# A change to a kernel

A Trainium2 kernel in Tile. Each change is traced through the code before it is run; then its result is given, and at the end why.

## The inputs

From the reference program:

~~~python
D_MODEL = 1024
BATCH = 1
SEQ = 128
DEPTH = 2
DEC_BATCH = 1
DEC_SEQ = 512
PAST_LEN = 128
GRID_W = 64
POOL_WIDTH = 256
POOL_GROUPS = 4
POOL_WINDOWS = (2, 4, 8, 16)
POOL_GROUP_DIM = POOL_WIDTH // POOL_GROUPS
CONV_WIDTH = 256
CONV_TAPS = 31
N_HEADS = 8
N_KV_HEADS = 2
HEAD_DIM = 64
Q_GROUP = N_HEADS // N_KV_HEADS
ATTN_WIDTH = N_HEADS * HEAD_DIM
KV_WIDTH = N_KV_HEADS * HEAD_DIM
MIX_WIDTH = POOL_WIDTH + CONV_WIDTH + ATTN_WIDTH
ATTN_OFFSET = POOL_WIDTH + 2 * CONV_WIDTH
IN_WIDTH = ATTN_OFFSET + ATTN_WIDTH + 2 * KV_WIDTH
WINDOW = 128
BLOCK = 128
D_FF = 2816
N_MOD = 9
ROPE_THETA = 10000.0
EPS = 1e-6
NEG_INF = -1e30
kernel_name = 'hymba_pool_conv_swa_macaron_dit_step'
_drawn_inputs = setup_inputs
def setup_inputs(seed: int = 0) -> dict:
    key = jax.random.key(seed)
    ks = jax.random.split(key, 26)
    D = D_MODEL
    def nrm(k, shape, s):
        return jax.random.normal(k, shape, jnp.float32) * s
    cache_shape = (DEC_BATCH, DEPTH, PAST_LEN, N_KV_HEADS, HEAD_DIM)
    return {
        'x_prompt': nrm(ks[0], (BATCH, SEQ, D), 1.0),
        'x_sample': nrm(ks[1], (DEC_BATCH, DEC_SEQ, D), 1.0),
        'cache_k': nrm(ks[2], cache_shape, 1.0),
        'cache_v': nrm(ks[3], cache_shape, 1.0),
        'c': nrm(ks[4], (DEC_BATCH, D), 1.0),
        'c_ctx': nrm(ks[5], (D,), 1.0),
        'mod_w': nrm(ks[6], (DEPTH, D, N_MOD * D), 0.5 * D ** -0.5),
        'mod_b': nrm(ks[7], (DEPTH, N_MOD * D), 0.02),
        'norm_g': 1.0 + nrm(ks[8], (DEPTH, 3, D), 0.02),
        'ffn1_wi': nrm(ks[9], (DEPTH, D, 2 * D_FF), D ** -0.5),
        'ffn1_wo': nrm(ks[10], (DEPTH, D_FF, D), D_FF ** -0.5),
        'ffn2_wi': nrm(ks[11], (DEPTH, D, 2 * D_FF), D ** -0.5),
        'ffn2_wo': nrm(ks[12], (DEPTH, D_FF, D), D_FF ** -0.5),
        'w_in': nrm(ks[13], (DEPTH, D, IN_WIDTH), D ** -0.5),
        'w_out': nrm(ks[14], (DEPTH, MIX_WIDTH, D), MIX_WIDTH ** -0.5),
        'pool_w': nrm(ks[15], (DEPTH, POOL_GROUPS, POOL_GROUP_DIM, POOL_GROUP_DIM), POOL_GROUP_DIM ** -0.5),
        'pool_scale': 1.0 + nrm(ks[16], (DEPTH, POOL_WIDTH), 0.1),
        'conv_dw': nrm(ks[17], (DEPTH, CONV_TAPS, CONV_WIDTH), CONV_TAPS ** -0.5),
        'conv_b': nrm(ks[18], (DEPTH, CONV_WIDTH), 0.02),
        'conv_norm_g': 1.0 + nrm(ks[19], (DEPTH, CONV_WIDTH), 0.02),
        'conv_pw': nrm(ks[20], (DEPTH, CONV_WIDTH, CONV_WIDTH), CONV_WIDTH ** -0.5),
        'q_norm_g': 1.0 + nrm(ks[21], (DEPTH, HEAD_DIM), 0.02),
        'k_norm_g': 1.0 + nrm(ks[22], (DEPTH, HEAD_DIM), 0.02),
        'sink': nrm(ks[23], (DEPTH, N_HEADS), 0.5),
    }
def setup_inputs(seed=0):
    import zlib
    import numpy as np
    out = dict(_drawn_inputs(seed))
    spreads = {}
    factors = {'cache_k': 4.528,
     'cache_v': 3.638,
     'norm_g': 2.832,
     'pool_scale': 2.871,
     'conv_b': 8.0,
     'conv_norm_g': 8.0,
     'q_norm_g': 8.0,
     'k_norm_g': 3.324,
     'sink': 8.0}
    for name, (base, spread) in spreads.items():
        noise = np.random.default_rng([zlib.crc32(name.encode()), seed]).standard_normal(out[name].shape)
        drawn = base * np.exp(spread * noise) if base else spread * noise
        out[name] = __import__('jax').numpy.asarray(drawn.astype(out[name].dtype))
    for name, factor in factors.items():
        out[name] = (out[name] * factor).astype(out[name].dtype)
    return out
~~~

## The kernel

This version passes the check below. Parts that the changes do not touch are left out, as marked.

~~~python
from contextlib import ExitStack
import numpy as np
import concourse.bass as bass
import concourse.tile as tile
from concourse import mybir
from concourse._compat import with_exitstack
F32 = mybir.dt.float32
F32R = mybir.dt.float32r
I32 = mybir.dt.int32
AF = mybir.ActivationFunctionType
ALU = mybir.AluOpType
PSUM = bass.MemoryType.PSUM
P = 128
D = 1024
KD = D // P
NLAT = 512
NCTX = 128
T = NLAT + NCTX
HALF = T // 2
DEPTH = 2
DFF = 2816
NH = DFF // P
EPS = 1e-6
TAPS = 31
GRID_W = 64
SEG = ((0, NLAT, 0), (NLAT, T, 1))
GROUPS = ((0, 6), (6, 12), (12, 18), (18, 22))
CPAD = TAPS // 2
CLEN = CPAD + NLAT + CPAD + NCTX + CPAD
COUT = NLAT + CPAD + NCTX
PPAD = 8
PLEN = PPAD + NLAT + PPAD + NCTX + PPAD
TMP = 688
FILL = (1,) * 20
FILL_MODS = ((5, 7, 6, 8), (1,), (5, 7, 6, 8))
BANKS = {"a": 3, "s": 2, "t": 1, "o": 1, "x": 1}
POOL_TAPS = 30
CONV_AT = 19
TAP_PLAN = ((1,) * 10 + (2,) * 10, (3,) * 10 + (0,) * 10)
EARLY = (2, 4)
PLAN = (0, 1, 0, 1, 0, 1, 0, 1, 0, 1, 0, 1, 0, 1, 0, 1, 0, 1, 0, 1)
WINDOWS = ((0, 3, 3), (0, 4, 1), (1, 4, 1), (2, 3, 0))
LTILE = (0, 1, 3, 4)
C_COS, C_SIN, C_MASK, C_EDGE, C_ID, C_SEL, C_W = 0, 512, 1024, 1792, 1872, 2000, 2002
C_N = 2004
def shape_constants():
    c = np.zeros((P, C_N), np.float32)
    t = np.arange(NLAT)
    inv = (10000.0 ** (-np.arange(0, 32, 2, dtype=np.float32) / np.float32(32))).astype(np.float32)
    for p in range(P):
        d = p % 64
        pos = (t // GRID_W if d < 32 else t % GRID_W).astype(np.float32)
        ang = pos * inv[d % 16]
        c[p, C_COS:C_COS + NLAT] = np.cos(ang)
        c[p, C_SIN:C_SIN + NLAT] = np.sin(ang) * (-1.0 if d % 32 < 16 else 1.0)
    q = np.arange(P)[:, None]
    k = np.arange(P)[None, :]
    c[:, C_MASK + 128:C_MASK + 256] = np.where(k >= q, 0.0, -1e30)
    c[:, C_MASK + 512:C_MASK + 640] = np.where(k <= q, 0.0, -1e30)
# ... lines 60 to 76 left out
def backbone(ctx: ExitStack, tc: tile.TileContext, ins, consts, y_prompt, y_sample, out_k, out_v):
    nc = tc.nc
    V, A, G, PE = nc.vector, nc.scalar, nc.gpsimd, nc.tensor
    one = ctx.enter_context(tc.tile_pool(name="one", bufs=1))
    wpool = ctx.enter_context(tc.tile_pool(name="w", bufs=2))
    work = ctx.enter_context(tc.tile_pool(name="work", bufs=2))
    psum = ctx.enter_context(tc.tile_pool(name="psum", bufs=2, space=PSUM))
    pair_no = [0]
    recent = {}
    use = {"pairs": ("aa", "ss", "at")}
    def bank(name, tag="o"):
        return psum.tile([P, 512], F32, tag=tag, name=name, bufs=BANKS[tag])
    def bank_pair(name):
        tags = use["pairs"][pair_no[0] % len(use["pairs"])]
        pair_no[0] += 1
        return bank(name + "_a", tags[0]), bank(name + "_b", tags[1])
    def tmp(name, n=T, dt=F32):
        return work.tile([P, n], dt, tag="tmp", name=name, padded_shape=[P, TMP], bufs=7)
    def half(name, n=512):
        return work.tile([P, n], F32, tag="S", name=name, padded_shape=[P, 512], bufs=7)
    def act(shape, dt, name):
        return work.tile(shape, dt, tag="act", name=name, bufs=9)
    def small(name, n):
        return work.tile([P, n], F32, tag="small", name=name, padded_shape=[P, 16], bufs=24)
    X = one.tile([P, KD, T], F32, name="X")
    con = one.tile([P, C_N], F32, name="con")
    nc.scalar.dma_start(out=con[:, C_ID:C_N], in_=consts[:, C_ID:C_N])
    ident = con[:, C_ID:C_ID + P]
    sel = con[:, C_SEL:C_SEL + 2]
    ones = one.tile([P, P], F32, name="ones")
    V.memset(ones, 1.0)
    def transposed(rows, name, srcs, queue):
        t = tmp(name + "_r", P)
        for r0, src in srcs:
            n = src.shape[0]
            queue.dma_start(out=t[r0:r0 + n, 0:src.shape[1]], in_=src)
        ps = bank(name + "_ps")
        PE.transpose(ps[:, :rows], t[:rows, :], ident[:rows, :rows])
        o = one.tile([P, rows], F32, name=name)
        V.tensor_copy(o, ps[:, :rows])
        return o
    cT = transposed(16, "cT", [
        (0, ins["c"].rearrange("b (k p) -> (b k) p", p=P)),
        (8, ins["c_ctx"].rearrange("(k p) -> k p", p=P)),
    ], nc.sync)
    C = one.tile([P, KD, 32], F32, name="C")
    V.memset(C, 0.0)
    for i in range(2):
        A.activation(out=C[:, :, i], in_=cT[:, 8 * i:8 * i + 8], func=AF.Silu)
    def bias_of(l, queue):
        return transposed(72, f"mod_b{l}", [(0, ins["mod_b"][l].rearrange("(r p) -> r p", p=P))], queue)
    mod_b = [bias_of(0, nc.scalar)]
    vec = transposed(60, "vec", [
        (0, ins["norm_g"].rearrange("l j (k p) -> (l j k) p", p=P)),
        (48, ins["pool_scale"].rearrange("l (k p) -> (l k) p", p=P)),
        (52, ins["conv_b"].rearrange("l (k p) -> (l k) p", p=P)),
        (56, ins["conv_norm_g"].rearrange("l (k p) -> (l k) p", p=P)),
    ], nc.scalar)
    par = {}
    def late_parameters():
        nc.gpsimd.dma_start(out=con[:, 0:C_ID], in_=consts[:, 0:C_ID])
        mod_b.append(bias_of(1, nc.gpsimd))
        par["taps"] = transposed(DEPTH * TAPS * 2, "taps", [(0, ins["conv_dw"].rearrange("l t (k p) -> (l t k) p", p=P))], nc.gpsimd)
        qkg = one.tile([P, 4], F32, name="qkg")
        for i, nm in enumerate(("q_norm_g", "k_norm_g")):
            for h in range(2):
                nc.gpsimd.dma_start(out=qkg[64 * h:64 * h + 64, 2 * i:2 * i + 2], in_=ins[nm].rearrange("l d -> d l"))
        sink = one.tile([P, 16], F32, name="sink")
        nc.gpsimd.dma_start(out=sink, in_=ins["sink"].rearrange("l h -> (l h)").partition_broadcast(P))
        nsink = one.tile([P, 16], F32, name="nsink")
        V.tensor_scalar(out=nsink, in0=sink, scalar1=-1.0, scalar2=None, op0=ALU.mult)
        par.update(qkg=qkg, sink=sink, nsink=nsink)
    for i in range(5):
        xt = act([P, D], F32, f"xt{i}")
        src = ins["x_sample"][0, i * P:(i + 1) * P, :] if i < 4 else ins["x_prompt"][0]
        nc.sync.dma_start(out=xt, in_=src)
        for q in range(2):
            ps = bank(f"xT{i}{q}", "ast"[(2 * i + q) % 3])
            for kk in range(4):
                k = 4 * q + kk
                PE.transpose(ps[:, kk * P:(kk + 1) * P], xt[:, k * P:(k + 1) * P], ident)
            V.tensor_copy(out=X[:, 4 * q:4 * q + 4, i * P:(i + 1) * P], in_=ps.rearrange("p (k t) -> p k t", k=4))
    modv = [one.tile([P, 9, KD, 2], F32, name=f"modv{l}") for l in range(DEPTH)]
    def modulation(l, v):
        st = {}
        def step(t):
            if t == 0:
                st["ps"] = bank(f"mod_{l}_{v}", "x")
            ps = st["ps"]
            raw = wpool.tile([P, 2, D], F32, tag="raw", name=f"mw_{l}_{v}_{t}", bufs=3)
            nc.sync.dma_start(
                out=raw,
                in_=ins["mod_w"][l, 2 * t * P:(2 * t + 2) * P, v * D:(v + 1) * D].rearrange("(k p) f -> p k f", p=P),
            )
            for kk in range(2):
                k = 2 * t + kk
                w = raw[:, kk, :].rearrange("p (j g c) -> p j g c", g=4, c=32)
                for g in range(4):
                    PE.matmul(ps[32 * g:32 * g + 32, 0:256], C[:, k, :], w[:, :, g, :], start=(k == 0), stop=(k == KD - 1))
            if t < 3:
                return
            mt = half(f"modT_{l}_{v}", 256)
            V.transpose(out=mt, in_=ps[:, 0:256])
            b = mod_b[l][:, v * KD:(v + 1) * KD].unsqueeze(2).to_broadcast([P, KD, 2])
            V.tensor_tensor(out=modv[l][:, v], in0=mt.rearrange("p (j c) -> p j c", c=32)[:, :, 0:2], in1=b, op=ALU.add)
        return [lambda t=t: step(t) for t in range(4)]
    def mod_steps(l, vs):
        return [f for v in vs for f in modulation(l, v)]
    def asmall(name):
        return work.tile([P, 2], F32, tag="asmall", name=name, bufs=16)
    def scale_of(l, j):
        a = small(f"a_{l}_{j}", 16)
        o = (l * 3 + j) * KD
        g = vec[:, o:o + KD].unsqueeze(2).to_broadcast([P, KD, 2])
        av = a.rearrange("p (k c) -> p k c", c=2)
        V.scalar_tensor_tensor(out=av, in0=modv[l][:, 3 * j + 1], scalar=1.0, in1=g, op0=ALU.add, op1=ALU.mult)
        return av
    def rsqrt(v, n, name):
        y = small(name + "_y", n)
        V.tensor_scalar(out=y.bitcast(I32), in0=v.bitcast(I32), scalar1=-0.5, scalar2=1597463007.0, op0=ALU.mult, op1=ALU.add)
        for i in range(3):
            w = small(f"{name}_w{i}", n)
            V.tensor_tensor(out=w, in0=y, in1=y, op=ALU.mult)
            V.scalar_tensor_tensor(out=w, in0=w, scalar=-0.5, in1=v, op0=ALU.mult, op1=ALU.mult)
            y2 = small(f"{name}_y{i}", n)
            V.scalar_tensor_tensor(out=y2, in0=w, scalar=1.5, in1=y, op0=ALU.add, op1=ALU.mult)
            y = y2
        return y
    def rstd_diag(acc, n, name):
        ps = bank(name + "_ss")
        for i in range(5):
            PE.matmul(ps[:, i:i + 1], acc[:, i * P:(i + 1) * P], ones[:, 0:1], start=True, stop=True)
        v = small(name + "_v", 5)
        V.tensor_scalar(out=v, in0=ps[:, 0:5], scalar1=1.0 / n, scalar2=EPS, op0=ALU.mult, op1=ALU.add)
        y = rsqrt(v, 5, name)
        dg = tmp(name + "_dg")
        dv = dg.rearrange("p (i c) -> p i c", c=P)
        V.tensor_tensor(out=dv, in0=ident.unsqueeze(1).to_broadcast([P, 5, P]), in1=y.unsqueeze(2).to_broadcast([P, 5, P]), op=ALU.mult)
        return dg
    def rstd_spread(dg, name, R):
        if R is None:
            R = work.tile([P, T], F32, tag="R", name=name, bufs=1)
        pbs = bank_pair(name)
        for s in range(2):
            pb = pbs[s]
            PE.matmul(pb[:, :HALF], ones, dg[:, s * HALF:(s + 1) * HALF], start=True, stop=True)
            A.activation(out=R[:, s * HALF:(s + 1) * HALF], in_=pb[:, :HALF], func=AF.Copy)
        return R
    def rstd_later(acc, n, name):
        R = []
        def get():
            if not R:
                R.append(rstd_spread(rstd_diag(acc, n, name), name, None))
            return R[0]
        return get
    def raw_tile(src, nk, name):
        raw = wpool.tile([P, nk, 256], F32, tag="raw", name=name, padded_shape=[P, KD, 256], bufs=3)
        nc.sync.dma_start(out=raw, in_=src.rearrange("(k p) f -> p k f", p=P))
        return raw
    def split_w(raw, nk, c, name):
        wh = wpool.tile([P, nk, P], F32R, tag="wh", name=name + "_h", padded_shape=[P, KD, P])
        wl = wpool.tile([P, nk, P], F32R, tag="wl", name=name + "_l", padded_shape=[P, KD, P])
        src = raw[:, :, c * P:(c + 1) * P]
        recent["act"] = A.activation(out=wh, in_=src, func=AF.Copy)
        V.tensor_tensor(out=wl, in0=src, in1=wh.bitcast(F32), op=ALU.subtract)
        return wh, wl
    def half_product(w, moving, nk, ps, lo, n):
        wh, wl = w
        for k in range(nk):
            h, l = moving(k)
            for i, (ww, xx) in enumerate(((wh, h), (wh, l), (wl, h))):
                PE.matmul(ps[:, :n], ww[:, k, :], xx[:, lo:lo + n], start=(k == 0 and i == 0), stop=(k == nk - 1 and i == 2))
    def product(w, moving, nk, extra, name, order=None):
        wh, wl = w
        pa, pb = bank_pair(name)
        nb = HALF + extra
        order = order or range(nk)
        for k in order:
            h, l = moving(k)
            for i, (ww, xx) in enumerate(((wh, h), (wh, l), (wl, h))):
                for ps, lo, n in ((pa, 0, HALF), (pb, HALF, nb)):
                    PE.matmul(ps[:, :n], ww[:, k, :], xx[:, lo:lo + n], start=(k == order[0] and i == 0), stop=(k == order[-1] and i == 2))
        return pa, pb
    def new_xa(name):
        return (work.tile([P, KD, T + 2], F32R, tag="xa", name=name + "_h"), work.tile([P, KD, T + 2], F32R, tag="xa", name=name + "_l"))
    def shift_cols(xa, l, j):
        h, lo = xa
        sh = modv[l][:, 3 * j]
        A.activation(out=h[:, :, T:T + 2], in_=sh, func=AF.Copy)
        V.tensor_tensor(out=lo[:, :, T:T + 2], in0=sh, in1=h[:, :, T:T + 2].bitcast(F32), op=ALU.subtract)
    def xa_chunk(xa, a, k):
        h, lo = xa
        for s, e, c in SEG:
            A.activation(out=h[:, k, s:e], in_=X[:, k, s:e], func=AF.Copy, scale=a[:, k, c:c + 1])
        for s, e, c in SEG:
            V.scalar_tensor_tensor(out=lo[:, k, s:e], in0=X[:, k, s:e], scalar=a[:, k, c:c + 1], in1=h[:, k, s:e].bitcast(F32), op0=ALU.mult, op1=ALU.subtract)
    def sq_chunk(acc, k, name):
        if k == 0:
            A.activation(out=acc, in_=X[:, 0, :], func=AF.Square)
        else:
            s = tmp(name)
            A.activation(out=s, in_=X[:, k, :], func=AF.Square)
            G.tensor_tensor(out=acc, in0=acc, in1=s, op=ALU.add)
    def xa_moving(xa):
        return lambda k: (xa[0][:, k, :], xa[1][:, k, :])
    def scaled(pa, pb, R, name):
        R = R()
        t = tmp(name + "_t")
        b = small(name + "_b", 2)
        V.tensor_copy(b, pb[:, HALF:HALF + 2])
        V.tensor_tensor(out=t[:, :HALF], in0=pa[:, :HALF], in1=R[:, :HALF], op=ALU.mult)
        recent["dve"] = V.tensor_tensor(out=t[:, HALF:], in0=pb[:, :HALF], in1=R[:, HALF:], op=ALU.mult)
        return t, b
    def residual(pa, pb, m, gate):
        for ps, o, s, e, c in ((pa, 0, 0, HALF, 0), (pb, HALF, HALF, NLAT, 0), (pb, HALF, NLAT, T, 1)):
            V.scalar_tensor_tensor(out=X[:, m, s:e], in0=ps[:, s - o:e - o], scalar=gate[:, m, c:c + 1], in1=X[:, m, s:e], op0=ALU.mult, op1=ALU.add)
    def gate_of(l, j, f):
        g = small(f"gate_{l}_{j}", 16)
        gv = g.rearrange("p (k c) -> p k c", c=2)
        V.tensor_scalar(out=gv, in0=modv[l][:, 3 * j + 2], scalar1=f, scalar2=None, op0=ALU.mult)
        return gv
    def ffn(l, j, xa, R, wi, wo, gate, after, fill, head=None):
        hid = {}
        def more():
            if fill:
                fill.pop(0)()
        def pair(p):
            sg = []
            for part in range(2):
                first = head if p + part == 0 else None
                if not first:
                    raw = raw_tile(wi[:, part * DFF + p * 256:part * DFF + (p + 1) * 256], KD, f"wi{l}{j}_{p}_{part}")
                more()
                for c in range(2):
                    nm = f"f{l}{j}_{p}_{part}{c}"
                    pa, pb = first[c] if first else product(split_w(raw, KD, c, nm), xa_moving(xa), KD, 2, nm)
                    t, b = scaled(pa, pb, R, nm)
                    if part == 0:
                        s = work.tile([P, T], F32, tag="sg", name=nm + "_s", padded_shape=[P, TMP], bufs=3)
                        for s0, e0, cc in SEG:
                            A.activation(out=s[:, s0:e0], in_=t[:, s0:e0], func=AF.Silu, bias=b[:, cc:cc + 1])
                        sg.append(s)
                    else:
                        for s0, e0, cc in SEG:
                            V.scalar_tensor_tensor(out=t[:, s0:e0], in0=t[:, s0:e0], scalar=b[:, cc:cc + 1], in1=sg[c][:, s0:e0], op0=ALU.add, op1=ALU.mult)
                        h = act([P, 2, T], F32R, nm + "_h")
                        A.activation(out=h[:, 0, :], in_=t, func=AF.Copy)
                        V.tensor_tensor(out=h[:, 1, :], in0=t, in1=h[:, 0, :].bitcast(F32), op=ALU.subtract)
                        hid[2 * p + c] = h
        def out_group(gi):
            lo, hi = GROUPS[gi]
            for mp in range(4):
                raw = raw_tile(wo[lo * P:hi * P, mp * 256:(mp + 1) * 256], hi - lo, f"wo{l}{j}_{gi}_{mp}")
                more()
                for c in range(2):
                    m = 2 * mp + c
                    nm = f"o{l}{j}_{gi}_{m}"
                    w = split_w(raw, hi - lo, c, nm)
                    pa, pb = product(w, lambda k: (hid[lo + k][:, 0, :], hid[lo + k][:, 1, :]), hi - lo, 0, nm)
                    residual(pa, pb, m, gate() if callable(gate) else gate)
                    if gi == len(GROUPS) - 1:
                        after(m)
        done = 0
        for p in range(NH // 2):
            pair(p)
            if done < len(GROUPS) and 2 * (p + 1) >= min(GROUPS[done][1] + 2, NH):
                out_group(done)
                done += 1
        while done < len(GROUPS):
            out_group(done)
            done += 1
    def mixer(l, xa, R, fill):
# ... lines 349 to 351 left out
        late = []
        def catch_up():
            while late:
                late.pop(0)()
        def u_chunks(col, name):
            raw = raw_tile(w_in[:, col:col + 256], KD, f"win{l}_{name}")
            for c in range(2):
                nm = f"u{l}_{name}{c}"
                w = split_w(raw, KD, c, nm)
                pa, pb = product(w, mv, KD, 2, nm)
                r = scaled(pa, pb, R, nm)
                catch_up()
                yield r
        def add_bias(t, b):
            for s, e, cc in SEG:
                V.tensor_scalar(out=t[:, s:e], in0=t[:, s:e], scalar1=b[:, cc:cc + 1], scalar2=None, op0=ALU.add)
        def head_stats(sq, ps):
            for i in range(5):
                PE.matmul(ps[:, 2 * i:2 * i + 2], sq[:, i * P:(i + 1) * P], sel, start=True, stop=True)
        def rope(t, dst, name):
            sh = half(name + "_sh", NLAT)
            V.stream_shuffle(out=sh, in_=t[:, :NLAT], mask=list(range(16, 32)) + list(range(16)))
            G.tensor_tensor(out=sh, in0=sh, in1=con[:, C_SIN:C_SIN + NLAT], op=ALU.mult)
            G.tensor_tensor(out=t[:, :NLAT], in0=t[:, :NLAT], in1=con[:, C_COS:C_COS + NLAT], op=ALU.mult)
            for s, ap in dst:
                n = ap.shape[1]
                V.tensor_tensor(out=ap, in0=t[:, s:s + n], in1=sh[:, s:s + n], op=ALU.add)
        def split(h, lo, src):
            A.activation(out=h, in_=src, func=AF.Copy)
            V.tensor_tensor(out=lo, in0=src, in1=h.bitcast(F32), op=ALU.subtract)
        mix = {}
        VS = work.tile([P, 6, 2, 64], F32, tag="VS", name=f"VS{l}", bufs=1)
        KC = work.tile([P, 2, 2, P], F32R, tag="KC", name=f"KC{l}", bufs=1)
        KS = [act([P, 2, T], F32R, f"KS{l}{g}") for g in range(2)]
        def keys(kt, kb, vt, vb):
            add_bias(kt, kb)
            add_bias(vt, vb)
            ksq = tmp(f"ksq{l}")
            A.activation(out=ksq, in_=kt, func=AF.Square)
            ps = bank(f"k{l}_st")
            head_stats(ksq, ps)
            kv_ = small(f"kv_{l}", 10)
            V.tensor_scalar(out=kv_, in0=ps[:, :10], scalar1=1.0 / 64, scalar2=EPS, op0=ALU.mult, op1=ALU.add)
            rk = rsqrt(kv_, 10, f"rk{l}").rearrange("p (i h) -> p i h", h=2)
            yield
            pk = bank_pair(f"rkb{l}")
            for h in range(2):
                dg = tmp(f"rkd{l}{h}")
                V.tensor_tensor(out=dg.rearrange("p (i c) -> p i c", c=P), in0=ident.unsqueeze(1).to_broadcast([P, 5, P]),
                                in1=rk[:, :, h:h + 1].to_broadcast([P, 5, P]), op=ALU.mult)
                for s in range(2):
                    PE.matmul(pk[s][64 * h:64 * h + 64, :HALF], ones[:, 0:64], dg[:, s * HALF:(s + 1) * HALF], start=True, stop=True)
            for s in range(2):
                V.scalar_tensor_tensor(out=kt[:, s * HALF:(s + 1) * HALF], in0=kt[:, s * HALF:(s + 1) * HALF], scalar=qkg[:, 2 + l:3 + l],
                                       in1=pk[s][:, :HALF], op0=ALU.mult, op1=ALU.mult)
            ps = bank(f"kc{l}")
            PE.transpose(ps[:, 0:P], kt[:, NLAT:T], ident)
            knew = half(f"knew{l}", P)
            A.activation(out=knew, in_=ps[:, 0:P], func=AF.Copy)
            nc.sync.dma_start(out=out_k[0, l].rearrange("s h d -> s (h d)"), in_=knew)
            cv = half(f"cv{l}", 256)
            nc.sync.dma_start(out=cv[:, 0:P], in_=ins["cache_k"][0, l].rearrange("s h d -> s (h d)"))
            nc.sync.dma_start(out=cv[:, P:2 * P], in_=ins["cache_v"][0, l].rearrange("s h d -> s (h d)"))
            pv = bank_pair(f"vT{l}")
            for i in range(5):
                PE.transpose(pv[i // 4][:, (i % 4) * P:(i % 4 + 1) * P], vt[:, i * P:(i + 1) * P], ident)
            vnew = half(f"vnew{l}", P)
            A.activation(out=vnew, in_=pv[1][:, 0:P], func=AF.Copy)
            nc.sync.dma_start(out=out_v[0, l].rearrange("s h d -> s (h d)"), in_=vnew)
            for ti, src in ((0, pv[0][:, 0:256]), (3, pv[0][:, 256:512]), (5, vnew), (2, cv[:, P:2 * P])):
                n = src.shape[1] // P
                A.activation(out=VS[:, ti:ti + n], in_=src.rearrange("p (i g d) -> p i g d", i=n, g=2), func=AF.Copy)
            yield
            kf = tmp(f"kf{l}")
            rope(kt, [(0, kf[:, 0:256]), (256, kf[:, 384:640])], f"kr{l}")
            ps = bank(f"ckT{l}")
            PE.transpose(ps[:, 0:P], cv[:, 0:P], ident)
            A.activation(out=kf[:, 256:384], in_=ps[:, 0:P], func=AF.Copy)
            for g in range(2):
                r, o = slice(64 * g, 64 * g + 64), slice(64 - 64 * g, 128 - 64 * g)
                for dst, src in ((lambda i: KS[g][:, i, :], kf), (lambda i: KC[:, g, i, :], kt[:, NLAT:T])):
                    A.activation(out=dst(0)[r], in_=src[r], func=AF.Copy)
                    A.activation(out=dst(0)[o], in_=src[r], func=AF.Copy)
                    V.tensor_tensor(out=dst(1)[r], in0=src[r], in1=dst(0)[r].bitcast(F32), op=ALU.subtract)
                    A.activation(out=dst(1)[o], in_=dst(1)[r].bitcast(F32), func=AF.Copy)
        sig = []
        def conv_gate():
            for c, (t, b) in enumerate(u_chunks(512, "cg")):
                hb = small(f"cgb{l}{c}", 2)
                V.tensor_scalar(out=hb, in0=b, scalar1=0.5, scalar2=None, op0=ALU.mult)
                for s, e, cc in SEG:
                    A.activation(out=t[:, s:e], in_=t[:, s:e], func=AF.Tanh, scale=0.5, bias=hb[:, cc:cc + 1])
                V.tensor_scalar(out=t, in0=t, scalar1=0.5, scalar2=0.5, op0=ALU.mult, op1=ALU.add)
                sig.append(t)
                yield
        glu = []
        def conv_value():
            for c, (t, b) in enumerate(u_chunks(256, "ca")):
                g = tmp(f"glu{l}{c}", CLEN)
                for o in (0, CPAD + NLAT, CLEN - CPAD):
                    G.memset(g[:, o:o + CPAD], 0.0)
                for s, e, cc in SEG:
                    o = CPAD + s + (CPAD if cc else 0)
                    V.scalar_tensor_tensor(out=g[:, o:o + e - s], in0=t[:, s:e], scalar=b[:, cc:cc + 1], in1=sig[c][:, s:e], op0=ALU.add, op1=ALU.mult)
                glu.append(g)
                yield
        QS, rq = {}, {}
        ys = [work.tile([P, COUT], F32, tag="sg", name=f"cy{l}{c}", padded_shape=[P, TMP], bufs=3) for c in range(2)]
        todo = [list(range(TAPS)), list(range(TAPS))]
        def conv_taps(c, n, behind=None):
            for tp in todo[c][:n]:
                y = ys[c]
                wt = taps[:, (l * TAPS + tp) * 2 + c:(l * TAPS + tp) * 2 + c + 1]
                src = glu[c][:, tp:tp + COUT]
                with tc.issue_after(behind.ins) if behind is not None else ExitStack():
                    if tp == 0:
                        V.tensor_scalar(out=y, in0=src, scalar1=wt, scalar2=vec[:, 52 + 2 * l + c:53 + 2 * l + c], op0=ALU.mult, op1=ALU.add)
                    elif c == 0 or tp > POOL_TAPS:
                        V.scalar_tensor_tensor(out=y, in0=src, scalar=wt, in1=y, op0=ALU.mult, op1=ALU.add)
                    else:
                        m = work.tile([P, COUT], F32, tag="sg", name=f"cm{l}{tp}", padded_shape=[P, TMP], bufs=3)
                        A.activation(out=m, in_=src, func=AF.Copy, scale=wt)
                        G.tensor_tensor(out=y, in0=y, in1=m, op=ALU.add)
            del todo[c][:n]
        def query_heads(t, c):
# ... lines 477 to 487 left out
            rp = work.tile([P, 10], F32, tag="rqp", name=f"rqp{l}{c}", bufs=4)
            V.tensor_scalar(out=rp, in0=r, scalar1=0.125, scalar2=None, op0=ALU.mult)
            rq[c] = rp
            Q = act([P, 2, T], F32R, f"QS{l}{c}")
# ... lines 492 to 495 left out
            QS[c] = Q
        def queries(qp):
            for c2, (t, b) in enumerate(u_chunks(768 + 256 * qp, f"q{qp}")):
                add_bias(t, b)
                late.append(lambda t=t, c=2 * qp + c2: query_heads(t, c))
                yield
        def pooling():
            pws = wpool.tile([P, 2, P], F32, tag="raw", name=f"pw{l}", padded_shape=[P, KD, 256], bufs=3)
            G.memset(pws, 0.0)
            for j in range(4):
                r = slice(64 * (j % 2), 64 * (j % 2) + 64)
                nc.sync.dma_start(out=pws[r, j // 2, r], in_=ins["pool_w"][l, j])
            pw = split_w(pws, 2, 0, f"pw{l}")
            parts = []
            def sums(c, u):
                sa, sb = tmp(f"pa{l}{c}", PLEN), tmp(f"pb{l}{c}", PLEN)
                G.tensor_tensor(out=sa[:, 1:PLEN], in0=u[:, 0:PLEN - 1], in1=u[:, 1:PLEN], op=ALU.add)
                if c == 0:
                    G.tensor_tensor(out=sb[64:128, 2:PLEN - 1], in0=sa[64:128, 1:PLEN - 2], in1=sa[64:128, 3:PLEN], op=ALU.add)
                    A.activation(out=sb[0:64, 2:PLEN - 1], in_=sa[0:64, 2:PLEN - 1], func=AF.Copy)
                else:
                    G.tensor_tensor(out=sb[:, 2:PLEN - 1], in0=sa[:, 1:PLEN - 2], in1=sa[:, 3:PLEN], op=ALU.add)
                    G.tensor_tensor(out=sa[:, 4:PLEN - 3], in0=sb[:, 2:PLEN - 5], in1=sb[:, 6:PLEN - 1], op=ALU.add)
                    A.activation(out=sb[0:64, 8:PLEN - 8], in_=sa[0:64, 8:PLEN - 8], func=AF.Copy)
                    G.tensor_tensor(out=sb[64:128, 8:PLEN - 8], in0=sa[64:128, 4:PLEN - 12], in1=sa[64:128, 12:PLEN - 4], op=ALU.add)
                e0 = C_EDGE + 40 * c
                for o, n, eo in ((PPAD, 8, 0), (NLAT, 24, 8), (PLEN - 16, 8, 32)):
                    V.tensor_tensor(out=sb[:, o:o + n], in0=sb[:, o:o + n], in1=con[:, e0 + eo:e0 + eo + n], op=ALU.mult)
                pooled = tmp(f"pp{l}{c}")
                for s, e, cc in SEG:
                    o = PPAD + s + (PPAD if cc else 0)
                    V.scalar_tensor_tensor(out=pooled[:, s:e], in0=sb[:, o:o + e - s], scalar=con[:, C_W + c:C_W + c + 1], in1=u[:, o:o + e - s], op0=ALU.mult, op1=ALU.subtract)
                ph, pl = tmp(f"ph{l}{c}", dt=F32R), tmp(f"plo{l}{c}", dt=F32R)
                split(ph, pl, pooled)
                parts.append((ph, pl))
            for c, (t, b) in enumerate(u_chunks(0, "pl")):
                u = tmp(f"pu{l}{c}", PLEN)
                for o in (0, PPAD + NLAT, PLEN - PPAD):
                    G.memset(u[:, o:o + PPAD], 0.0)
                for s, e, cc in SEG:
                    o = PPAD + s + (PPAD if cc else 0)
                    V.tensor_scalar(out=u[:, o:o + e - s], in0=t[:, s:e], scalar1=b[:, cc:cc + 1], scalar2=None, op0=ALU.add)
                late.append(lambda c=c, u=u: sums(c, u))
                yield
            catch_up()
            for c, (ph, pl) in enumerate(parts):
                w = (pw[0][:, c:c + 1, :], pw[1][:, c:c + 1, :])
                pa, pb = product(w, lambda k: (ph, pl), 1, 0, f"po{l}{c}")
                m = act([P, 2, T], F32R, f"mixp{l}{c}")
                psc = vec[:, 48 + 2 * l + c:49 + 2 * l + c]
                for ps, o in ((pa, 0), (pb, HALF)):
                    A.activation(out=m[:, 0, o:o + HALF], in_=ps[:, :HALF], func=AF.Copy, scale=psc)
                    V.scalar_tensor_tensor(out=m[:, 1, o:o + HALF], in0=ps[:, :HALF], scalar=psc, in1=m[:, 0, o:o + HALF].bitcast(F32), op0=ALU.mult, op1=ALU.subtract)
                mix[c] = (m[:, 0, :], m[:, 1, :])
                yield
        def early_taps():
            for cc, e in enumerate(("dve", "act")):
                conv_taps(cc, EARLY[cc], recent[e])
        def convolution():
            cacc, csq, ca = tmp(f"cacc{l}", COUT), tmp(f"csq{l}", COUT), tmp(f"ca{l}")
            A.activation(out=cacc, in_=ys[0], func=AF.Square)
            A.activation(out=csq, in_=ys[1], func=AF.Square)
            for s, e, cc in SEG:
                o = s + (CPAD if cc else 0)
                G.tensor_tensor(out=ca[:, s:e], in0=cacc[:, o:o + e - s], in1=csq[:, o:o + e - s], op=ALU.add)
            yield
            dg = rstd_diag(ca, 256.0, f"rc{l}")
            yield
            RC = rstd_spread(dg, f"rc{l}", tmp(f"RC{l}"))
            cw_raw = wpool.tile([P, 2, 256], F32, tag="raw", name=f"cpw{l}", padded_shape=[P, KD, 256], bufs=3)
            nc.sync.dma_start(out=cw_raw, in_=ins["conv_pw"][l].rearrange("(k p) f -> p k f", p=P))
            hs = []
            for c in range(2):
                z = ys[c]
                for s, e, cc in SEG:
                    o = s + (CPAD if cc else 0)
                    V.tensor_tensor(out=z[:, s:e], in0=ys[c][:, o:o + e - s], in1=RC[:, s:e], op=ALU.mult)
                z = z[:, :T]
                hg = small(f"chg{l}{c}", 1)
                V.tensor_scalar(out=hg, in0=vec[:, 56 + 2 * l + c:57 + 2 * l + c], scalar1=0.5, scalar2=None, op0=ALU.mult)
                th = tmp(f"cth{l}{c}")
                A.activation(out=th, in_=z, func=AF.Tanh, scale=hg)
                V.scalar_tensor_tensor(out=z, in0=th, scalar=1.0, in1=z, op0=ALU.add, op1=ALU.mult)
                hh, hl = tmp(f"ch{l}{c}", dt=F32R), tmp(f"cl{l}{c}", dt=F32R)
                A.activation(out=hh, in_=z, func=AF.Copy, scale=hg)
                V.scalar_tensor_tensor(out=hl, in0=z, scalar=hg, in1=hh.bitcast(F32), op0=ALU.mult, op1=ALU.subtract)
                hs.append((hh, hl))
                yield
            for c in range(2):
                w = split_w(cw_raw, 2, c, f"cpw{l}{c}")
                pa, pb = product(w, lambda k: hs[k], 2, 0, f"cp{l}{c}")
                mh, ml = tmp(f"mch{l}{c}", dt=F32R), tmp(f"mcl{l}{c}", dt=F32R)
                for ps, o in ((pa, 0), (pb, HALF)):
                    split(mh[:, o:o + HALF], ml[:, o:o + HALF], ps[:, :HALF])
                mix[2 + c] = (mh, ml)
                yield
        def unit(c, blk, m):
# ... lines 593 to 619 left out
            for hd in range(2):
                V.tensor_scalar(out=sl[hd], in0=sl[hd], scalar1=lsum[:, hd:hd + 1], scalar2=None, op0=ALU.mult)
                ps = bank(f"{nm}t{hd}", "t")
                for j in range(nt):
                    PE.transpose(ps[:, j * P:(j + 1) * P], sl[hd][:, j * P:(j + 1) * P], ident)
                i_act = A.activation(out=sl[hd], in_=ps[:, :n], func=AF.Copy)
            po = bank(f"{nm}o", "o")
            for j in range(nt):
                for hd in range(2):
                    PE.matmul(po[64 * hd:64 * hd + 64, 0:P], VS[:, 5 if ctx_ else t0 + j, g, :], sl[hd][:, j * P:(j + 1) * P], start=(j == 0), stop=(j == nt - 1))
            cs = slice(blk * P, (blk + 1) * P)
            split(m[:, 0, cs], m[:, 1, cs], po[:, 0:P])
            return i_dve, i_act
        def out_chunks(ks, part, then):
            g2 = None
            for mp in range(4):
                raw = wpool.tile([P, 4, 256], F32, tag="raw", name=f"wout{l}_{part}_{mp}", padded_shape=[P, KD, 256], bufs=3)
                for i, k in enumerate(ks):
                    if i % 2 == 0:
                        src = ins["w_out"][l][k * P:(k + 2) * P, mp * 256:(mp + 1) * 256]
                        nc.sync.dma_start(out=raw[:, i:i + 2, :], in_=src.rearrange("(k p) f -> p k f", p=P))
                for c in range(2):
                    m = 2 * mp + c
                    nm = f"p{l}_{part}_{m}"
                    w = split_w(raw, 4, c, nm)
                    pa, pb = product(w, lambda i: mix[ks[i]], 4, 0, nm)
                    g2 = g2 or gate_of(l, 1, 1.0)
                    residual(pa, pb, m, g2)
                    catch_up()
                    then(m)
                    yield
        for _ in conv_gate():
            pass
        for _ in conv_value():
            pass
        kv = []
        for tb in u_chunks(1280, "kv"):
            kv += tb
            early_taps()
        k_steps = keys(*kv)
        next(k_steps)
        for _ in queries(0):
            early_taps()
            next(k_steps, None)
        next(k_steps, None)
        use["pairs"] = ("aa",)
        def background():
            yield from queries(1)
            yield from pooling()
            yield from out_chunks([0, 1, 4, 5], 0, lambda m: None)
        bg = background()
        i = 0
        for c in range(4):
            m = act([P, 2, T], F32R, f"mixa{l}{c}")
            mix[4 + c] = (m[:, 0, :], m[:, 1, :])
            for blk in range(5):
                behind = unit(c, blk, m)
                for _ in range(FILL[i]):
                    if fill:
                        fill.pop(0)()
                for cc in range(2):
                    conv_taps(cc, TAP_PLAN[cc][i], behind[cc])
                if i == CONV_AT:
                    for cc in range(2):
                        conv_taps(cc, TAPS, behind[cc])
                    conv = convolution()
                if i >= CONV_AT:
                    next(conv, None)
                for _ in range(PLAN[i]):
                    next(bg)
                i += 1
        for _ in conv:
            next(bg, None)
        for _ in bg:
            pass
        use["pairs"] = ("aa", "ss", "at")
        while fill:
            fill.pop(0)()
        a, xa2, acc = prepare(l, 2, f"xa{l}2")
        def then(m):
            xa_chunk(xa2, a, m)
            sq_chunk(acc, m, f"sq{l}2_{m}")
        for _ in out_chunks([6, 7, 2, 3], 1, then):
            pass
        return a, xa2, acc
    def prepare(l, j, name, shift=True):
        a = scale_of(l, j)
        xa = new_xa(name)
        if shift:
            shift_cols(xa, l, j)
        acc = tmp(name + "_acc")
        return a, xa, acc
    for f in mod_steps(0, (1,)):
        f()
    a, xa, acc = prepare(0, 0, "xa00", shift=False)
    raw = raw_tile(ins["ffn1_wi"][0][:, 0:256], KD, "wi00_0_0")
    ws = [split_w(raw, KD, c, f"f00_0_0{c}") for c in range(2)]
    for k in range(KD):
        sq_chunk(acc, k, f"sq00_{k}")
    for k in range(KD):
        xa_chunk(xa, a, k)
    head = [bank_pair(f"f00_0_0{c}") for c in range(2)]
    for w, ps in zip(ws, head):
        half_product(w, xa_moving(xa), KD, ps[0], 0, HALF)
    for f in mod_steps(0, (0,)):
        f()
    shift_cols(xa, 0, 0)
    for w, ps in zip(ws, head):
        half_product(w, xa_moving(xa), KD, ps[1], HALF, HALF + 2)
    R = rstd_later(acc, float(D), "r00")
    for l in range(DEPTH):
        last = l == DEPTH - 1
        st = {}
        def after1(m, l=l, st=st):
            if m == 0:
                st["a"], st["xa"], st["acc"] = prepare(l, 1, f"xa{l}1")
            xa_chunk(st["xa"], st["a"], m)
            sq_chunk(st["acc"], m, f"sq{l}1_{m}")
        fill = [late_parameters] + mod_steps(0, [v for v in (2, 4, 3, 5, 7, 6, 8) if v not in FILL_MODS[0]]) if l == 0 else []
        g1 = {}
        def gate1(l=l, g1=g1):
            if "g" not in g1:
                g1["g"] = gate_of(l, 0, 0.5)
            return g1["g"]
        ffn(l, 0, xa, R, ins["ffn1_wi"][l], ins["ffn1_wo"][l], gate1, after1, fill, head if l == 0 else None)
        R = rstd_later(st["acc"], float(D), f"r{l}1")
        a, xa, acc = mixer(l, st["xa"], R, mod_steps(0, FILL_MODS[0]) + mod_steps(1, FILL_MODS[1]) if l == 0 else mod_steps(1, FILL_MODS[2]))
        R = rstd_later(acc, float(D), f"r{l}2")
        st = {}
        def after2(m, l=l, st=st, last=last):
            if not last:
                if m == 0:
                    st["a"], st["xa"], st["acc"] = prepare(l + 1, 0, f"xa{l + 1}0")
                xa_chunk(st["xa"], st["a"], m)
                sq_chunk(st["acc"], m, f"sq{l + 1}0_{m}")
                return
            ps = bank_pair(f"y{m}")
            for i in range(5):
                PE.transpose(ps[i // 4][:, (i % 4) * P:(i % 4 + 1) * P], X[:, m, i * P:(i + 1) * P], ident)
            ysb = tmp(f"ysb{m}")
            A.activation(out=ysb[:, 0:512], in_=ps[0], func=AF.Copy)
            V.tensor_copy(out=ysb[:, 512:640], in_=ps[1][:, 0:P])
            nc.sync.dma_start(out=y_sample[0, :, m * P:(m + 1) * P].rearrange("(i p) f -> p i f", p=P), in_=ysb[:, 0:512].rearrange("p (i f) -> p i f", f=P))
            nc.scalar.dma_start(out=y_prompt[0, :, m * P:(m + 1) * P], in_=ysb[:, 512:640])
        fill = [] if last else mod_steps(l + 1, [v for v in (1, 0, 2, 4, 3, 5, 7, 6, 8) if v not in FILL_MODS[1] + FILL_MODS[2]])
        g3 = gate_of(l, 2, 0.5)
        ffn(l, 2, xa, R, ins["ffn2_wi"][l], ins["ffn2_wo"][l], g3, after2, fill)
        if not last:
            xa, acc = st["xa"], st["acc"]
            R = rstd_later(acc, float(D), f"r{l + 1}0")
_INS = ["x_prompt", "x_sample", "cache_k", "cache_v", "c", "c_ctx", "mod_w", "mod_b", "norm_g", "ffn1_wi", "ffn1_wo", "ffn2_wi", "ffn2_wo",
        "w_in", "w_out", "pool_w", "pool_scale", "conv_dw", "conv_b", "conv_norm_g", "conv_pw", "q_norm_g", "k_norm_g", "sink"]
_OUTS = [((1, NCTX, D), "float32"), ((1, NLAT, D), "float32"), ((1, DEPTH, NCTX, 2, 64), "float32"), ((1, DEPTH, NCTX, 2, 64), "float32")]
def kernel(**inputs):
# ... lines 774 to 777 left out
    for name in _INS:
        a = np.ascontiguousarray(inputs[name])
        arrays[f"in_{name}_dram"] = a
        args[name] = nc.dram_tensor(f"in_{name}_dram", a.shape, mybir.dt.from_np(a.dtype), kind="ExternalInput").ap()
    con = shape_constants()
    arrays["in_shape_constants_dram"] = con
    con_ap = nc.dram_tensor("in_shape_constants_dram", con.shape, F32, kind="ExternalInput").ap()
    outs = [nc.dram_tensor(f"out_{i}_dram", shape, mybir.dt.from_np(np.dtype(dtype)), kind="ExternalOutput").ap() for i, (shape, dtype) in enumerate(_OUTS)]
# ... lines 786 to 790 left out
~~~

## The check

Each version is built for the chip and then run in the instruction-level simulator with its race detector on. The run must end, and the outputs must be finite and agree with the reference within bounds. A version can fail by a data race, a semaphore race, a deadlock, NaN or inf, wrong values, a read of memory that it has not written, or a refusal by the build. The simulator fills memory that was never written with NaN and refuses most reads of bytes that still belong to an earlier tile. Tile gives a tile its slot at its first write; tiles of one tag take their slots in the order in which the code first writes them, while other ready work may be reordered; a deadlock over slots is found when the kernel is built.

## Change 1, to the kernel above

~~~diff
--- before.py
+++ after.py
@@ -35,9 +35,10 @@
 FILL_MODS = ((5, 7, 6, 8), (1,), (5, 7, 6, 8))
 BANKS = {"a": 3, "s": 2, "t": 1, "o": 1, "x": 1}
 POOL_TAPS = 30
-CONV_AT = 19
+CONV_AT = 14
 TAP_PLAN = ((1,) * 10 + (2,) * 10, (3,) * 10 + (0,) * 10)
-EARLY = (2, 4)
+ORDER, BEHIND = ("kv", "q0", "cg", "ca"), ("q1", "pl")
+EARLY = {}
 PLAN = (0, 1, 0, 1, 0, 1, 0, 1, 0, 1, 0, 1, 0, 1, 0, 1, 0, 1, 0, 1)
 WINDOWS = ((0, 3, 3), (0, 4, 1), (1, 4, 1), (2, 3, 0))
 LTILE = (0, 1, 3, 4)
@@ -146,16 +147,19 @@
         nsink = one.tile([P, 16], F32, name="nsink")
         V.tensor_scalar(out=nsink, in0=sink, scalar1=-1.0, scalar2=None, op0=ALU.mult)
         par.update(qkg=qkg, sink=sink, nsink=nsink)
-    for i in range(5):
+    def load_x(i):
         xt = act([P, D], F32, f"xt{i}")
-        src = ins["x_sample"][0, i * P:(i + 1) * P, :] if i < 4 else ins["x_prompt"][0]
-        nc.sync.dma_start(out=xt, in_=src)
+        nc.sync.dma_start(out=xt, in_=ins["x_sample"][0, i * P:(i + 1) * P, :] if i < 4 else ins["x_prompt"][0])
+        return xt
+    def place_x(i, xt):
         for q in range(2):
             ps = bank(f"xT{i}{q}", "ast"[(2 * i + q) % 3])
             for kk in range(4):
                 k = 4 * q + kk
                 PE.transpose(ps[:, kk * P:(kk + 1) * P], xt[:, k * P:(k + 1) * P], ident)
             V.tensor_copy(out=X[:, 4 * q:4 * q + 4, i * P:(i + 1) * P], in_=ps.rearrange("p (k t) -> p k t", k=4))
+    for i in range(3):
+        place_x(i, load_x(i))
     modv = [one.tile([P, 9, KD, 2], F32, name=f"modv{l}") for l in range(DEPTH)]
     def modulation(l, v):
         st = {}
@@ -264,11 +268,11 @@
         sh = modv[l][:, 3 * j]
         A.activation(out=h[:, :, T:T + 2], in_=sh, func=AF.Copy)
         V.tensor_tensor(out=lo[:, :, T:T + 2], in0=sh, in1=h[:, :, T:T + 2].bitcast(F32), op=ALU.subtract)
-    def xa_chunk(xa, a, k):
+    def xa_chunk(xa, a, k, seg=SEG):
         h, lo = xa
-        for s, e, c in SEG:
+        for s, e, c in seg:
             A.activation(out=h[:, k, s:e], in_=X[:, k, s:e], func=AF.Copy, scale=a[:, k, c:c + 1])
-        for s, e, c in SEG:
+        for s, e, c in seg:
             V.scalar_tensor_tensor(out=lo[:, k, s:e], in0=X[:, k, s:e], scalar=a[:, k, c:c + 1], in1=h[:, k, s:e].bitcast(F32), op0=ALU.mult, op1=ALU.subtract)
     def sq_chunk(acc, k, name):
         if k == 0:
@@ -303,13 +307,14 @@
         def pair(p):
             sg = []
             for part in range(2):
-                first = head if p + part == 0 else None
-                if not first:
+                if head and p == 0:
+                    raw = raws[part]
+                else:
                     raw = raw_tile(wi[:, part * DFF + p * 256:part * DFF + (p + 1) * 256], KD, f"wi{l}{j}_{p}_{part}")
                 more()
                 for c in range(2):
                     nm = f"f{l}{j}_{p}_{part}{c}"
-                    pa, pb = first[c] if first else product(split_w(raw, KD, c, nm), xa_moving(xa), KD, 2, nm)
+                    pa, pb = head.pop(0) if head else product(split_w(raw, KD, c, nm), xa_moving(xa), KD, 2, nm)
                     t, b = scaled(pa, pb, R, nm)
                     if part == 0:
                         s = work.tile([P, T], F32, tag="sg", name=nm + "_s", padded_shape=[P, TMP], bufs=3)
@@ -548,9 +553,6 @@
                     V.scalar_tensor_tensor(out=m[:, 1, o:o + HALF], in0=ps[:, :HALF], scalar=psc, in1=m[:, 0, o:o + HALF].bitcast(F32), op0=ALU.mult, op1=ALU.subtract)
                 mix[c] = (m[:, 0, :], m[:, 1, :])
                 yield
-        def early_taps():
-            for cc, e in enumerate(("dve", "act")):
-                conv_taps(cc, EARLY[cc], recent[e])
         def convolution():
             cacc, csq, ca = tmp(f"cacc{l}", COUT), tmp(f"csq{l}", COUT), tmp(f"ca{l}")
             A.activation(out=cacc, in_=ys[0], func=AF.Square)
@@ -648,24 +650,29 @@
                     catch_up()
                     then(m)
                     yield
-        for _ in conv_gate():
-            pass
-        for _ in conv_value():
-            pass
-        kv = []
-        for tb in u_chunks(1280, "kv"):
-            kv += tb
-            early_taps()
-        k_steps = keys(*kv)
-        next(k_steps)
-        for _ in queries(0):
-            early_taps()
-            next(k_steps, None)
-        next(k_steps, None)
+        k_steps = []
+        def key_value():
+            kv = []
+            for tb in u_chunks(1280, "kv"):
+                kv += tb
+                yield
+            k_steps.append(keys(*kv))
+            next(k_steps[0])
+        pieces = {"cg": conv_gate, "ca": conv_value, "kv": key_value, "q0": lambda: queries(0), "q1": lambda: queries(1), "pl": pooling}
+        for nm in ORDER:
+            for _ in pieces[nm]():
+                if nm in EARLY:
+                    for cc, e in enumerate(("dve", "act")):
+                        conv_taps(cc, EARLY[nm][cc], recent[e])
+                if k_steps and nm != "kv":
+                    next(k_steps[0], None)
+        catch_up()
+        next(k_steps[0], None)
+        next(k_steps[0], None)
         use["pairs"] = ("aa",)
         def background():
-            yield from queries(1)
-            yield from pooling()
+            for nm in BEHIND:
+                yield from pieces[nm]()
             yield from out_chunks([0, 1, 4, 5], 0, lambda m: None)
         bg = background()
         i = 0
@@ -712,20 +719,32 @@
     for f in mod_steps(0, (1,)):
         f()
     a, xa, acc = prepare(0, 0, "xa00", shift=False)
-    raw = raw_tile(ins["ffn1_wi"][0][:, 0:256], KD, "wi00_0_0")
-    ws = [split_w(raw, KD, c, f"f00_0_0{c}") for c in range(2)]
+    raws = [raw_tile(ins["ffn1_wi"][0][:, 0:256], KD, "wi00_0_0")]
+    xts = [load_x(i) for i in (3, 4)]
+    raws.append(raw_tile(ins["ffn1_wi"][0][:, DFF:DFF + 256], KD, "wi00_0_1"))
+    for k in range(KD):
+        xa_chunk(xa, a, k, ((0, HALF, 0),))
+    head = []
+    for c in range(3):
+        nm = f"f00_0_{c // 2}{c % 2}"
+        head.append((split_w(raws[c // 2], KD, c % 2, nm), bank_pair(nm)))
+        if c < 2:
+            half_product(head[c][0], xa_moving(xa), KD, head[c][1][0], 0, HALF)
+        if c == 0:
+            for i, xt in zip((3, 4), xts):
+                place_x(i, xt)
+    for k in range(KD):
+        xa_chunk(xa, a, k, ((HALF, NLAT, 0), (NLAT, T, 1)))
+    for f in mod_steps(0, (0,)):
+        f()
     for k in range(KD):
         sq_chunk(acc, k, f"sq00_{k}")
-    for k in range(KD):
-        xa_chunk(xa, a, k)
-    head = [bank_pair(f"f00_0_0{c}") for c in range(2)]
-    for w, ps in zip(ws, head):
-        half_product(w, xa_moving(xa), KD, ps[0], 0, HALF)
-    for f in mod_steps(0, (0,)):
-        f()
+    for i, c in ((1, 0), (1, 1), (0, 2), (1, 2)):
+        half_product(head[c][0], xa_moving(xa), KD, head[c][1][i], i * HALF, HALF)
     shift_cols(xa, 0, 0)
-    for w, ps in zip(ws, head):
-        half_product(w, xa_moving(xa), KD, ps[1], HALF, HALF + 2)
+    for w, (pa, pb) in head:
+        half_product(w, xa_moving(xa), KD, pb[:, HALF:HALF + 2], T, 2)
+    head = [ps for w, ps in head]
     R = rstd_later(acc, float(D), "r00")
     for l in range(DEPTH):
         last = l == DEPTH - 1
~~~

### Trace

1. The hunks, in order.
 - Constants: `CONV_AT` 19 to 14, `ORDER`/`BEHIND` added, `EARLY = {}`.
 - `load_x`/`place_x`: tag `act` (9 slots), PSUM tags from `"ast"`; only tiles 0 to 2 are placed at once.
 - `xa_chunk` gains `seg`.
 - `pair`: raw tiles come from `raws`, and `head` is popped one pair at a time.
 - `early_taps` removed.
 - Mixer: pieces run in the order kv, q0, cg, ca, then q1 and pl in the background.
 - Prologue: `raws` (tag `raw`, 3 slots), three `split_w` (tags `wh`/`wl`, 2 slots each), three `bank_pair`, X tiles 3 and 4 placed in the middle, the product in halves, and the two shift columns as separate matmuls.

2. X data. `place_x(i, load_x(i))` for 0, 1, 2 writes columns 0 to 383. The first `xa_chunk(xa, a, k, ((0, HALF, 0),))` reads columns 0 to 319, all written. Tiles 3 and 4 write 384 to 639 before the second `xa_chunk`, which reads 320 to 639 with scales for c=0 and c=1. `sq_chunk` reads all of X after that placement. No unwritten column of X is read.

3. The product groups in one bank. For pair 0, `pa` receives xa columns 0 to 319. `pb` receives `i * HALF` = 320, n = 320, in columns 0 to 319. The last loop writes `pb[:, HALF:HALF + 2]` from xa columns T to T+1, which `shift_cols` wrote just before. Does the second `start=True` in the bank of `pb` spoil the first group? The Trainium skill's PSUM page says such a matmul clears has-written bits and leaves data; the 320-column group has already ended, so its sums stay. All 322 columns that `scaled` reads are written. Values hold here.

4. Slots of `wh` and `wl`. `wpool` has bufs=2, and three weights are split while `head` keeps all three until the final loop. Is the third split stuck? Its first write waits for the last reader of weight 0, which is the two-column matmul of pair 0. That matmul needs `shift_cols`, the modulation of v=0, the `pb` of pair 0 and weight 0, none of which needs weight 2. In written order, however, PE reaches `(0, 2), (1, 2)` before it, and ACT and DVE reach the third split before `shift_cols`. This closes only if the scheduler moves the ready work ahead of the waiting split and matmuls. Tile may reorder ready work, so this is a possible stall and not a certain one. The `raw` tag has two slots kept by `raws` and one free for the eight modulation raws and later tiles, which advance one at a time.

5. PSUM pairs of the prologue. `use["pairs"]` is `("aa", "ss", "at")` and `pair_no` starts at 0. The calls before the head (`transposed`, `place_x`, `modulation`) use `bank`, which does not touch `pair_no`. So the head takes:
 - c=0: call 0, `aa`
 - c=1: call 1, `ss`
 - c=2: call 2, `at`

 `BANKS` gives a 3, s 2, t 1, o 1, x 1, eight in all.

6. The placements between them. Tile 3 takes `"ast"[6 % 3]` = a and `"ast"[7 % 3]` = s; tile 4 takes t and a. The `pb` of pair 0 has no slot yet, because its first write is `(1, 0)`. First writes of tag a are thus: pa0, xT30, xT41, pb0, pa2. The two xT tiles end with their `V.tensor_copy`, which depends on nothing later. At most pa0 and two more are held, so this part fits. After the prologue tag a holds pa0, pb0, pa2 (3 of 3), tag s holds pa1, pb1 (2 of 2), and tag t holds pb2 (1 of 1).

7. What reads those banks? In `ffn` the first `pair(0)`, c=0, does `head.pop(0)` and calls `scaled(pa, pb, R, nm)`. Its first line is `R = R()`, and this is the first call of `rstd_later(acc, float(D), "r00")`. `more()` before it runs `late_parameters`, whose transposes use tag o, freed by their copies. `rstd_diag` uses tag o too. Then `rstd_spread` executes `pbs = bank_pair(name)`: call 3, 3 % 3 = 0, hence `aa`.

8. Can `r00_a` get a slot of tag a? All earlier first writes of the tag come before it, so pa0, pb0 and pa2 must have slots, and one must be released.
 - pa0 is released after `in0=pa[:, :HALF], in1=R[:, :HALF]`, which needs R.
 - pb0 is released after `in0=pb[:, :HALF], in1=R[:, HALF:]`, which needs R. The `tensor_copy` of its two columns is ready but is not its last reader.
 - pa2 is released in its own `scaled` at part 1, c=0, which also multiplies by R.

 R is written by `A.activation(out=R[...], in_=pb[:, :HALF])` from `r00_a` and `r00_b`. So R waits for a slot of tag a, and every holder of tag a waits for R. Reordering does not help, since these are data edges and slot edges.

9. Is the count right against the version before? There the head made two calls, `aa` and `ss`, and the spread was call 2, `at`: one a slot free (2 of 3 held) and t free. The third head pair now holds exactly those two banks and shifts the spread to `aa`. No bank of tags a, s or t is free when R is made. The cycle stands.

10. `pair` indices. Part 0: `head` holds 3, `raw = raws[0]`. Part 1: `head` holds 1, `raw = raws[1]`; c=0 pops it, and c=1 computes `split_w(raws[1], KD, 1, ...)`. At p=1 `head` is empty. For later `ffn` calls `head=None` is falsy in both tests. This indexing is correct.

11. Mixer order. `k_steps` gets its generator in the second resumption of `key_value`, after both u chunks. `queries(0)` advances it twice, giving the norm, transposes, rope and KS writes; the final `next` calls have a default. `catch_up()` empties `late` before attention. `ca` follows `cg`, so `sig[c]` exists. `EARLY = {}` means no taps run before the loop, and `glu` exists by then.

12. Taps and convolution. At i=14 the `conv_taps(cc, TAPS, ...)` call finishes all remaining taps before `convolution()` squares `ys`. Its six yields fall on i=14 to 19, so `mix[2]` and `mix[3]` exist before `out_chunks([6, 7, 2, 3], ...)`. `unit` and `query_heads` are partly left out; nothing here rests on them.

13. Weighing. The `wh` stall of step 4 depends on how work is reordered. The bank cycle of steps 7 and 8 is fixed by tag counts and data edges on every schedule, and it lies in the first FFN. A slot cycle of this kind should be found when the kernel is built, before any value exists. The forecast is a deadlock over PSUM slots of tag a at the `r00` spread.

Verdict before the run: it deadlocks (chance of passing: 3 in 100).

### Result

The version deadlocked.

~~~text
DeadlockException: Deadlock detected!
Tile f00_1_01_h_804 (needed by I-806, InstActivation from kernel.py::244) is waiting for a slot of tag 'wh' of pool 'w' (bufs=2); all of that tag's slots are held by f00_0_11_h_666, f00_1_00_h_742.
Tile f00_0_11_a_670 (needed by I-672, InstMatmult from kernel.py::262) is waiting for a slot of tag 's' of pool 'psum' (bufs=2); all of that tag's slots are held by f00_0_01_a_273, f00_0_01_b_274.
Tile f00_1_00_b_747 (needed by I-749, InstMatmult from kernel.py::262) is waiting for a slot of tag 't' of pool 'psum' (bufs=1); all of that tag's slots are held by f00_0_10_b_304.
Tile r00_a_623 (needed by I-625, InstMatmult from kernel.py::226) is waiting for a slot of tag 'a' of pool 'psum' (bufs=3); all of that tag's slots are held by f00_0_00_a_219, f00_0_00_b_220, f00_0_10_a_303.
Tile mw_0_2_3_1008 (needed by I-1009, InstDMACopy from kernel.py::171) is waiting for a slot of tag 'raw' of pool 'w' (bufs=3); all of that tag's slots are held by wi00_1_0_730, wi00_1_1_866, wi00_2_0_1006.
If the tiles on a line above must be live at the same time, raise bufs= for their tag or give some of them another tag.
  line 805, in kernel: with tile.TileContext(nc, schedule_with_timeline_sim=True) as tc:
~~~

## Trying a fix

Steps 7 to 9 found it: `r00_a_623` waits for tag `a` (three slots, as `BANKS` says), held by `f00_0_00_a_219`, `f00_0_00_b_220` and `f00_0_10_a_303`, which wait for R. The spread needs a bank outside the head's six; tag `o` is free after `r00_ss`.

~~~diff
--- before.py
+++ after.py
@@ -221,7 +221,6 @@
         if R is None:
             R = work.tile([P, T], F32, tag="R", name=name, bufs=1)
-        pbs = bank_pair(name)
         for s in range(2):
-            pb = pbs[s]
+            pb = bank(f"{name}_sp{s}")
             PE.matmul(pb[:, :HALF], ones, dg[:, s * HALF:(s + 1) * HALF], start=True, stop=True)
             A.activation(out=R[:, s * HALF:(s + 1) * HALF], in_=pb[:, :HALF], func=AF.Copy)
~~~

Each half of R now takes the one `o` bank in turn: the statistics bank ends with its `tensor_scalar`, the first half with its activation. Neither needs a head bank, so R can be made and the six banks released. The later pair rotation shifts by one, and the new mixer order has not been reached by a run; its `tmp`, `act` and `raw` counts appear to fit, with the left-out lines of `query_heads` and `unit` the remaining risk. Chance of passing: 86 in 100.

The patched version passed the check.

The run confirms that every spread can be made and that the new mixer order builds and gives right values, though the patched version was not run on a chip. The patch cures the fault. It gives up the overlap of a spread's two halves, also in the spreads that had free banks; by the same count of banks a choice of tags for `r00` alone should do, with `x` beside `o`. "shifts by one" is false: each later spread drops a call as well.

## Why change 1 failed

The deciding rule is that a slot is reused only after its tile's last reader, so no order of the ready work opens a bank whose last reader needs a value that itself needs such a bank. The check's description says that a deadlock over slots is found when the kernel is built, and the message names waiting tiles and holders. Before the change two head calls left the spread a free pair.

On a chip. The build stops while the instructions are being ordered, so no program exists and nothing reaches a chip.

The trace in hindsight. The forecast was right. Steps 5 to 8 decided it, and step 9 gives the right contrast with the version before. Step 4 is false in "one free for the eight modulation raws": after `raws`, `mod_steps(0, (0,))` loads four, since the four for v=1 come earlier. Its "two slots kept by `raws`" is false for those loads as well: the last reader of `raws[0]` is the second split, which is written before them, so only `raws[1]` is kept, for the fourth split. Its doubt over a third weight in two `wh` slots is settled: the `wh` holders are `f00_0_11_h_666` and `f00_1_00_h_742`, later weights, so all three head weights got slots. The other waiting lines of the message are later work piled up behind the cycle. Steps 11 and 12 touch `query_heads` and `unit`, partly left out, without using them for the finding. The failing build said nothing of the mixer steps; the patched version passed with the new mixer order in place.

To carry over. When a change keeps more tiles open until a shared factor is computed, list the tags that the factor's own tiles take (here by the rotation of `bank_pair`) and check that none of these tags has all its slots held by tiles waiting for the factor.
